# A change to a kernel

A Trainium2 kernel in Tile. Each change is traced through the code before it is run; then its result is given, and at the end why.

## The inputs

From the reference program:

~~~python
D_MODEL = 1024
BATCH = 1
SEQ = 512
DEPTH = 2
N_MIXERS = 2
N_S5_LAYERS = (DEPTH + 1) // 2
N_ATTN_LAYERS = DEPTH // 2
S5_GROUP = 16
S5_GROUPS = D_MODEL // S5_GROUP
S5_STATE = 64
S5_DT_MIN = 1e-3
S5_DT_MAX = 1e-1
S5_EIG_CLIP = -1e-4
ATTN_HEAD_DIM = 64
ATTN_HEADS = D_MODEL // (2 * ATTN_HEAD_DIM)
Q_BLOCK = 128
REL_BUCKETS = 32
REL_MAX_DIST = 128
D_FF = 2816
CONV_WIDTH = 3
NORM_EPS = 1e-6
SUBLN_EPS = 1e-5
kernel_name = "hybrid_s5_diffattn_convffn_encoder"
_drawn_inputs = setup_inputs
def setup_inputs(seed: int = 0) -> dict:
    key = jax.random.key(seed)
    ks = jax.random.split(key, 32)
    nA, nB = N_S5_LAYERS, N_ATTN_LAYERS
    G, P, C = S5_GROUPS, S5_STATE, S5_GROUP
    D, F, dh = D_MODEL, D_FF, ATTN_HEAD_DIM
    nrm = jax.random.normal
    f32 = jnp.float32
    lam_im_base = jnp.pi * jnp.arange(P, dtype=f32)
    return {
        "x": nrm(ks[0], (BATCH, SEQ, D), f32),
        "rel_bias": 0.5 * nrm(ks[1], (REL_BUCKETS, ATTN_HEADS), f32),
        "norm_mix_g": 1.0 + 0.02 * nrm(ks[2], (DEPTH, D), f32),
        "norm_ffn_g": 1.0 + 0.02 * nrm(ks[3], (DEPTH, D), f32),
        "final_norm_g": 1.0 + 0.02 * nrm(ks[4], (D,), f32),
        "s5_lambda_re": -0.5 + 0.01 * nrm(ks[5], (nA, 2, G, P), f32),
        "s5_lambda_im": lam_im_base + 0.01 * nrm(ks[6], (nA, 2, G, P), f32),
        "s5_log_step": jax.random.uniform(ks[7], (nA, 2, G), f32,
                                          minval=math.log(S5_DT_MIN), maxval=math.log(S5_DT_MAX)),
        "s5_b_re": nrm(ks[8], (nA, 2, G, P, C), f32) * (0.5 / C) ** 0.5,
        "s5_b_im": nrm(ks[9], (nA, 2, G, P, C), f32) * (0.5 / C) ** 0.5,
        "s5_c_re": nrm(ks[10], (nA, 2, G, C, P), f32) * (0.5 / P) ** 0.5,
        "s5_c_im": nrm(ks[11], (nA, 2, G, C, P), f32) * (0.5 / P) ** 0.5,
        "s5_d": nrm(ks[12], (nA, D), f32),
        "s5_glu_w": nrm(ks[13], (nA, D, D), f32) * D ** -0.5,
        "s5_glu_b": 0.01 * nrm(ks[14], (nA, D), f32),
        "attn_w_qkv": nrm(ks[15], (nB, D, 3 * D), f32) * D ** -0.5,
        "attn_lambda_q1": 0.1 * nrm(ks[16], (nB, dh), f32),
        "attn_lambda_k1": 0.1 * nrm(ks[17], (nB, dh), f32),
        "attn_lambda_q2": 0.1 * nrm(ks[18], (nB, dh), f32),
        "attn_lambda_k2": 0.1 * nrm(ks[19], (nB, dh), f32),
        "attn_subln_g": 1.0 + 0.02 * nrm(ks[20], (nB, 2 * dh), f32),
        "attn_w_o": nrm(ks[21], (nB, D, D), f32) * D ** -0.5,
        "ffn_w_up": nrm(ks[22], (DEPTH, D, 2 * F), f32) * D ** -0.5,
        "ffn_conv_w": nrm(ks[23], (DEPTH, CONV_WIDTH, 2 * F), f32) * CONV_WIDTH ** -0.5,
        "ffn_conv_b": 0.01 * nrm(ks[24], (DEPTH, 2 * F), f32),
        "ffn_w_down": nrm(ks[25], (DEPTH, F, D), f32) * F ** -0.5,
    }
def setup_inputs(seed=0):
    import zlib
    import numpy as np
    out = dict(_drawn_inputs(seed))
    spreads = {}
    factors = {'norm_ffn_g': 2.976,
     'final_norm_g': 24.284,
     's5_lambda_re': 200.0,
     's5_glu_b': 8.0,
     'attn_subln_g': 84.306,
     'ffn_conv_b': 4.931,
     's5_lambda_im': 24.32,
     's5_log_step': 25.515,
     's5_b_re': 33.728,
     's5_b_im': 33.56,
     's5_c_re': 33.704,
     's5_c_im': 33.4}
    for name, (base, spread) in spreads.items():
        noise = np.random.default_rng([zlib.crc32(name.encode()), seed]).standard_normal(out[name].shape)
        drawn = base * np.exp(spread * noise) if base else spread * noise
        out[name] = __import__('jax').numpy.asarray(drawn.astype(out[name].dtype))
    for name, factor in factors.items():
        out[name] = (out[name] * factor).astype(out[name].dtype)
    return out
~~~

## The kernel

This version passes the check below. Parts that the changes do not touch are left out, as marked.

~~~python
import math
from contextlib import ExitStack
import numpy as np
import concourse.bass as bass
import concourse.tile as tile
from concourse import mybir
from concourse._compat import with_exitstack
F32 = mybir.dt.float32
F32R = mybir.dt.float32r
I32 = mybir.dt.int32
AF = mybir.ActivationFunctionType
ALU = mybir.AluOpType
AX = mybir.AxisListType
PSUM = bass.MemoryType.PSUM
D = 1024
T = 512
NF = 22
LAMBDA_INIT = 0.8 - 0.6 * math.exp(-0.3 * 1)
EXP_C = [1.0 / math.factorial(k) for k in range(8)]
LOG2E = 1.4426950408889634
LN2_HI = 0.693359375
LN2_LO = -2.12194440e-4
MAGIC = 12582912.0
TWO_PI_1 = 6.28125
TWO_PI_2 = float(np.float32(np.round((2 * math.pi - 6.28125) * 2 ** 21) / 2 ** 21))
TWO_PI_3 = float(np.float32(2 * math.pi - 6.28125 - TWO_PI_2))
PI_CLAMP = 3.1415925
C_GLUB, C_MIX1, C_FFN0, C_FFN1, C_FIN, C_CW, C_CB, C_SUB = 0, 8, 16, 24, 32, 40, 304, 392
NVEC = 393
DBG = None
@with_exitstack
def trunk(ctx, tc, xs, xt, sp, bx, cx, sv, vec, lamv, biasw, wglu, wup, wdn, wv, wqk, wo, out):
    nc = tc.nc
    V, S, G, PE, SY = nc.vector, nc.scalar, nc.gpsimd, nc.tensor, nc.sync
    def pool(name, bufs, side=None, space=None):
        kw = dict(name=name, bufs=bufs, reuse_waits="tile")
        if side:
            kw["side"] = side
        if space:
            kw["space"] = space
        return tc.alloc_tile_pool(**kw)
    ctx.enter_context(tc.manual_schedule())
# ... lines 43 to 45 left out
    def arena(dt, shape, name):
        return ap_.tile(shape, dt, tag="A", name=name)
    u = hup.tile([128, 64, 64], F32, tag="hu", name="u")
    s5c = pool("s5c", 1, "left")
    spt = s5c.tile([128, 3, 64], F32, name="spt")
    cft = s5c.tile([128, 2, 2, 2, 32], F32, name="cft")
    prd = s5c.tile([128, 2, 2, 2, 32], F32, name="prd")
    sct = s5c.tile([128, 192], F32, name="sct")
    svt = s5c.tile([128, 64 + 16 + 16 + 128], F32, name="svt")
    ident = const.tile([128, 128], F32, name="ident")
    vect = const.tile([128, NVEC], F32, name="vect")
    izp = pool("iz", 1, "left")
    IZ = izp.tile([128, 64, 2, 2, 32], F32, name="IZ")
    syp = pool("syp", 4, "left")
    cpool = pool("cpool", 1, "right")
    cxt = cpool.tile([128, 2, 2048 + 16], F32, name="cxt")
    PR = cpool.tile([128, 8, 128], F32, name="PR")
    PI = cpool.tile([128, 8, 128], F32, name="PI")
    vs = pool("vs", 1, "right")
    bxt = arena(F32, [128, 2, 2048], "bxt")
    SY.dma_start(out=spt, in_=sp)
    SY.dma_start(out=svt, in_=sv[:, 0:224])
    for i in range(4):
        SY.dma_start(out=u[:, 16 * i:16 * i + 16], in_=xs[:, 1024 * i:1024 * i + 1024])
    SY.dma_start(out=ident, in_=sv[:, 224:352])
    SY.dma_start(out=bxt, in_=bx)
    SY.dma_start(out=cxt, in_=cx)
    SY.dma_start(out=vect, in_=vec)
    gnu = svt[:, 0:64]
    dq = svt[:, 64:80]
    dmask = svt[:, 80:96]
    bd = svt[:, 96:224]
    ones = const.tile([128, 1], F32, name="ones")
    V.memset(ones, 1.0)
    warm = s5c.tile([128, 1], F32, name="warm")
    S.activation(warm, ones, AF.Sin)
    units = [(wglu[i], 2048) for i in range(4)]
    def ffn_units(l):
        us = [(wup[l, j], 2048) for j in range(12)]
        us += [(wdn[l, m], 1408) for m in range(8)]
        us += [(wup[l, j], 2048) for j in range(12, 22)]
        us += [(wdn[l, 8 + m], 1408) for m in range(8)]
        return us
# ... lines 89 to 93 left out
    class WStream:
        def __init__(self):
            self.raw, self.hl, self.nd, self.ns, self.cur = {}, {}, 0, 0, -1
        def dma(self):
            i = self.nd
            if i < len(units):
                src, n = units[i]
                r = self.rawp.tile([128, 2048], F32, tag="raw", name=f"raw{i}")
                SY.dma_start(out=r[:, 0:n], in_=src)
                self.raw[i] = r
                self.nd += 1
        def split(self, half, parts="hl", eng=V):
            i = self.ns
            if i >= len(units):
                return
            n = units[i][1]
            if half == 0 and "h" in parts:
                self.hl[i] = (
                    self.whl.tile([128, 2048], F32R, tag="hi", name=f"hi{i}"),
                    self.whl.tile([128, 2048], F32R, tag="lo", name=f"lo{i}"),
                )
            h0, h1 = (0, n // 256 * 128) if half == 0 else (n // 256 * 128, n)
            hi, lo = self.hl[i]
            if "h" in parts:
                S.activation(hi[:, h0:h1], self.raw[i][:, h0:h1], AF.Copy)
            if "l" in parts:
                eng.tensor_tensor(lo[:, h0:h1], self.raw[i][:, h0:h1], hi[:, h0:h1].bitcast(F32), op=ALU.subtract)
                if half == 1:
                    del self.raw[i]
                    self.ns += 1
        def start(self):
            self.cur += 1
            while self.nd < min(self.cur + 3, len(units)):
                self.dma()
            return self.hl.pop(self.cur)
    ws = WStream()
    def rsqrt(dst, src, tmp, iters=3, V=V):
        V.tensor_scalar(dst.bitcast(I32), src.bitcast(I32), -0.5, 1597463007.0, op0=ALU.mult, op1=ALU.add)
        for _ in range(iters):
            V.tensor_tensor(tmp, dst, dst, op=ALU.mult)
            if V is G:
                V.tensor_tensor(tmp, tmp, src, op=ALU.mult)
                V.tensor_scalar(tmp, tmp, -0.5, 1.5, op0=ALU.mult, op1=ALU.add)
                V.tensor_tensor(dst, dst, tmp, op=ALU.mult)
                continue
            V.scalar_tensor_tensor(tmp, tmp, -0.5, src, op0=ALU.mult, op1=ALU.mult)
            V.scalar_tensor_tensor(dst, tmp, 1.5, dst, op0=ALU.add, op1=ALU.mult)
    def chains(*gens):
        live = list(gens)
        while live:
            for g in list(live):
                try:
                    next(g)
                except StopIteration:
                    live.remove(g)
# ... lines 149 to 153 left out
    def tmp(n=64):
        o = nxt[0]
        nxt[0] += n
        assert nxt[0] <= 4096
        return tsc[:, o:o + n]
    ssp = ps1.tile([128, 512], F32, tag="k", name="ssp", bufs=2)
    for i in range(4):
        S.activation(sq[:, 1024 * i:1024 * i + 1024], uf[:, 1024 * i:1024 * i + 1024], AF.Square)
    for i in range(8):
        PE.matmul(ssp, lhsT=bd, rhs=sq[:, 512 * i:512 * i + 512], start=(i == 0), stop=(i == 7))
    def gain(g0, g1):
        for gi in range(g0, g1):
            S.activation(u[:, gi], u[:, gi], AF.Copy, scale=gnu[:, gi:gi + 1])
    for c in range(3, 8):
        ug = u[:, 8 * c:8 * c + 8]
        G.tensor_tensor(ug, ug, gnu[:, 8 * c:8 * c + 8].unsqueeze(2).to_broadcast([128, 8, 64]), op=ALU.mult)
    lre, lim, lst = spt[:, 0], spt[:, 1], spt[:, 2]
    def vexp(dst, z):
# ... lines 172 to 174 left out
        V.tensor_scalar(n, z, LOG2E, MAGIC, op0=ALU.mult, op1=ALU.add)
        yield
        V.tensor_scalar(n, n, MAGIC, None, op0=ALU.subtract)
        yield
        V.scalar_tensor_tensor(r, n, -LN2_HI, z, op0=ALU.mult, op1=ALU.add)
        yield
        V.scalar_tensor_tensor(r, n, -LN2_LO, r, op0=ALU.mult, op1=ALU.add)
        yield
        V.tensor_scalar(p, r, EXP_C[7], None, op0=ALU.mult)
        yield
        for k in range(6, 0, -1):
            V.scalar_tensor_tensor(p, p, EXP_C[k], r, op0=ALU.add, op1=ALU.mult)
            yield
        V.tensor_scalar(r.bitcast(I32), n, 127.0, 8388608.0, op0=ALU.add, op1=ALU.mult)
        yield
        V.scalar_tensor_tensor(dst, p, 1.0, r, op0=ALU.add, op1=ALU.mult)
# ... lines 191 to 193 left out
    def ch_den():
        V.tensor_scalar(lre, lre, -1e-4, None, op0=ALU.min)
        yield
        V.tensor_tensor(q1, lre, lre, op=ALU.mult)
        yield
        V.tensor_tensor(q2, lim, lim, op=ALU.mult)
        yield
        V.tensor_tensor(den, q1, q2, op=ALU.add)
        yield
        V.reciprocal(den, den)
        yield
    def ch_ang():
        V.tensor_tensor(ang, step, lim, op=ALU.mult)
# ... lines 207 to 209 left out
        V.tensor_scalar(nn, nn, MAGIC, None, op0=ALU.subtract)
# ... lines 211 to 218 left out
        S.activation(sh, rr, AF.Sin, scale=0.5)
# ... lines 220 to 224 left out
        V.tensor_tensor(cs, sh, sh, op=ALU.mult)
# ... lines 226 to 228 left out
    def ch_mag():
        V.tensor_tensor(zz, step, lre, op=ALU.mult)
        yield
        yield from vexp(mag, zz)
# ... lines 233 to 235 left out
    PRh = s5c.tile([128, 9, 64], F32, name="PRh")
    PIh = s5c.tile([128, 9, 64], F32, name="PIh")
# ... lines 238 to 247 left out
        V.tensor_tensor(v[0], ar, br, op=ALU.mult)
        yield
        V.tensor_tensor(v[1], ai, bi, op=ALU.mult)
        yield
        V.tensor_tensor(v[2], ar, bi, op=ALU.mult)
        yield
        V.tensor_tensor(v[3], ai, br, op=ALU.mult)
        yield
        V.tensor_tensor(orr, v[0], v[1], op=ALU.subtract)
        yield
        V.tensor_tensor(oi, v[2], v[3], op=ALU.add)
        yield
    def pk(k, n=1):
        if n == 1:
            return PRh[:, k], PIh[:, k]
        return [x[:, k:k + 1].to_broadcast([128, n, 64]) for x in (PRh, PIh)]
# ... lines 264 to 268 left out
        V.tensor_tensor(q1, nr, lre, op=ALU.mult)
# ... lines 270 to 272 left out
        V.tensor_tensor(q2, nr, lim, op=ALU.mult)
        yield
        V.tensor_tensor(q1, q1, q3, op=ALU.add)
        yield
        V.tensor_tensor(q4, q4, q2, op=ALU.subtract)
# ... lines 278 to 283 left out
    def ch_p():
        yield from cmul(*pk(2), *pk(1), *pk(1), 1, alt=1)
        yield from cmul(*pk(4), *pk(2), *pk(2), 1, alt=1)
# ... lines 287 to 292 left out
    F = {}
    def ftab(g4):
        if g4 == 0:
            f = F[g4] = vs.tile([128, 2, 2, 8, 16], F32, name="F0")
        else:
            f = F[g4] = ps1.tile([128, 2, 2, 8, 16], F32, tag="F", name="F", bufs=2)
# ... lines 299 to 311 left out
    rst = s5c.tile([128, 64], F32, name="rst")
    def tok():
        ss, ms, rt = tmp(), tmp(), tmp()
        V.tensor_reduce(ss, ssp.rearrange("p (g j) -> p j g", j=64), axis=AX.X, op=ALU.add)
        G.tensor_scalar(ms, ss, 1.0 / D, 1e-6, op0=ALU.mult, op1=ALU.add)
        rsqrt(rst, ms, rt, V=G)
    def unorm(c):
        ub = u[:, 8 * c:8 * c + 8]
        G.tensor_tensor(ub, ub, rst.unsqueeze(1).to_broadcast([128, 8, 64]), op=ALU.mult)
    ddg = vs.tile([128, 16, 16], F32, name="ddg")
# ... lines 322 to 331 left out
    KF = syp.tile([128, 64, 16], F32, tag="yy", name="KF")
    KB = syp.tile([128, 64, 16], F32, tag="yy", name="KB")
    Xb, Yb = (bxt[:, i].rearrange("p (d c) -> p d c", c=16) for i in range(2))
    X1, X2 = (cxt[:, i, 0:2048].rearrange("p (d c) -> p d c", c=16) for i in range(2))
    def bc(x, d0):
        return x[:, d0:d0 + 8].unsqueeze(2).to_broadcast([128, 8, 8, 16])
    def kbc(tab):
        return tab.rearrange("p k d -> p d k").unsqueeze(3).to_broadcast([128, 8, 8, 16])
    W = []
    def wbuild():
        for b4 in range(4):
            wt = arena(F32, [128, 2, 16, 8, 16], f"W{b4}")
            W.append(wt)
            for hf in range(2):
                for dr in range(2):
                    d0 = dr * 64 + (2 * b4 + hf) * 8
                    dst = wt[:, dr, hf * 8:hf * 8 + 8]
                    w2 = cpool.tile([128, 8, 8, 16], F32, tag="w2", name="w2", bufs=1)
# ... lines 350 to 375 left out
    def in_mm(b, vts):
        p2, dr = divmod(b, 2)
        if b < 15:
            ips = ps1.tile([128, 4, 2, 64], F32, tag="ips", name="ips", bufs=1)
        else:
            ips = ps1.tile([128, 8, 2, 64], F32, tag="vb2", name="ips", bufs=1)[:, 0:4]
# ... lines 382 to 393 left out
    def kt(p2, kq):
        ktp = ps1.tile([128, 2, 2, 128], F32, tag="k", name="ktp", bufs=2)
        for dr in range(2):
            for q in range(2):
                PE.transpose(ktp[:, dr, q], kq[:, dr, q], ident)
        for dr, kk in ((0, KF), (1, KB)):
            S.copy(
                kk[:, p2 * 8:p2 * 8 + 8].rearrange("p (q i) c -> p q i c", q=2),
                ktp[:, dr].rearrange("p q (i c) -> p q i c", c=32)[:, :, :, 0:16],
            )
    vtt, kqs = {}, {}
    kps = None
    def vmul(b):
        p2, dr = divmod(b, 2)
        f = F[p2 // 2]
        fl = (p2 % 2) * 8
        vb = vs.tile([128, 8, 8, 16], F32, tag="vb", name="vb", bufs=4)
        V.tensor_tensor(vb, bc(Xb, dr * 64 + p2 * 8), kbc(f[:, dr, 0, :, fl:fl + 8]), op=ALU.mult)
        return vb, f[:, dr, 1, :, fl:fl + 8]
    vnext = vmul(0)
    for b in range(19):
        p2, dr = divmod(b, 2)
        if b < 16:
            d0 = dr * 64 + p2 * 8
            vb, f2 = vnext
            vb2 = ps1.tile([128, 8, 8, 16], F32, tag="vb2", name="vb2", bufs=1)
# ... lines 420 to 424 left out
        for q in range(2):
            if b < 16:
                last = b == 15 and q == 1
                vtp = ps1.tile([128, 4, 128], F32, tag="F" if last else "vtp", name="vtp", bufs=2 if last else 1)
                for i in range(4):
                    PE.transpose(vtp[:, i], vb[:, q * 4 + i].rearrange("p k c -> p (k c)"), ident)
                vt = vs.tile([128, 4, 128], F32, tag="vt", name="vt", bufs=4)
# ... lines 432 to 438 left out
        if b < 16:
            if dr == 0:
                kps = ps1.tile([128, 2, 2, 128], F32, tag="k", name="kps", bufs=2)
# ... lines 442 to 452 left out
            if dr == 1:
                kq = vs.tile([128, 2, 2, 128], F32, tag="kq", name="kq", bufs=2)
# ... lines 455 to 476 left out
    TT = tp.tile([128, 8, 64, 16], F32, name="TT")
    for t in range(8):
        SY.dma_start(out=TT[0:16 * (t + 1), t], in_=KF[16 * (7 - t):128])
# ... lines 480 to 483 left out
    acc = [s5c.tile([128, 2, 32], F32, name=f"acc{i}") for i in range(2)]
    def intra(bk):
        yp = ps2.tile([128, 4, 8, 16], F32, tag="yp", name="yp", bufs=8)
        yb[bk] = yp
        for pl in range(4):
            for e in range(2):
                gi = (bk * 4 + pl) * 2 + e
                PE.matmul(yp[64 * e:64 * e + 64, pl], lhsT=u[:, gi], rhs=TT[:, :, gi], start=(pl == 0), stop=False,
                          skip_group_check=True)
    NB, NH = 8, 6
    ys = [s5c.tile([128, 4, 8, 16], F32, name=f"ys{i}") for i in range(8 - NB)]
# ... lines 495 to 500 left out
    St = syp.tile([128, 8, 2, 2, 32], F32, tag="yy", name="St")
    V.memset(St[:, 0], 0.0)
    def out_half(bk, half, dr):
        yp = yb[bk]
        j0 = 32 * half
        for pl in range(4):
            pr = bk * 4 + pl
            for e in range(2):
                gl = (pr % 8) * 2 + e
                r0 = 64 * e + j0
                PE.matmul(yp[r0:r0 + 32, pl], lhsT=IZ[:, j0:j0 + 32, dr, e, pr], rhs=W[pr // 8][:, dr, gl],
                          start=False, stop=True, skip_group_check=True, tile_position=(0, r0))
    S.activation(warm, ones, AF.Gelu_apprx_tanh)
    def states(St, b8, dr):
        for e in range(2):
            for ri in range(2):
                src = St[64 * e:64 * e + 64, :, dr, ri]
                if dr == 0:
                    dst = IZ[64 * ri:64 * ri + 64, b8:b8 + 8, dr, e]
                else:
                    dst = IZ[64 * ri:64 * ri + 64, 56 - b8:64 - b8, dr, e]
                    src = src[:, ::-1]
                (V.tensor_copy if b8 == 56 and dr == 1 else S.copy)(dst, src)
    for s in range(64):
        sl = s % 8
        cur = St[:, sl]
        if s < 63:
            if sl == 7:
                Sn = syp.tile([128, 8, 2, 2, 32], F32, tag="yy", name="St")
# ... lines 530 to 558 left out
    ws.rawp = pool("raw", 2, "right")
    ws.whl = pool("whl", 2, "right")
    ws.dma()
    ws.dma()
    gx = [None, None]
    def ghl(m):
        i = (m % 4) * 2 + m // 4
        t = gx[i // 4]
        return t[:, i % 4, 0], t[:, i % 4, 1]
    Yt = {}
    def out_fin(bk):
        if bk >= NB:
            yb[bk] = ps2.tile([128, 4, 8, 16], F32, tag="yp", name="yp", bufs=8)
            for pl in range(4):
                pr = bk * 4 + pl
                for dr in range(2):
                    for e in range(2):
                        PE.matmul(yb[bk][64 * e:64 * e + 64, pl], lhsT=IZ[:, :, dr, e, pr],
                                  rhs=W[pr // 8][:, dr, (pr % 8) * 2 + e], start=(pl + dr == 0), stop=True,
                                  skip_group_check=True)
        else:
            if bk == 0:
                out_half(0, 1, 0)
# ... lines 582 to 585 left out
        if bk % 2 == 0:
            Yt[bk // 2] = syp.tile([128, 8, 8, 16], F32, tag="yy", name="Y")
        Y = Yt[bk // 2]
        dst = Y[:, :, (bk % 2) * 4:(bk % 2) * 4 + 4]
        src = yb.pop(bk).rearrange("p r t c -> p t r c")
        if bk >= NB:
            V.tensor_tensor(dst, src, ys[bk - NB].rearrange("p r t c -> p t r c"), op=ALU.add)
        else:
            V.tensor_copy(dst, src)
    def gelu(blk):
        Y = Yt.pop(blk)
        if blk % 2 == 0:
            gx[blk // 2] = arena(F32R, [128, 4, 2, 512], f"gx{blk}")
        for e in range(2):
            tr = ps2.tile([128, 64, 8], F32, tag="yp", name="tr", bufs=8)
            for t in range(8):
                PE.transpose(tr[:, :, t], Y[64 * e:64 * e + 64, t].rearrange("p r c -> p (r c)"),
                             ident[64 * e:64 * e + 64, 64 * e:64 * e + 64])
            gt = gtp.tile([128, 512], F32, tag="gt", name="gt")
            S.activation(gt, tr.rearrange("p j t -> p (j t)"), AF.Gelu_apprx_tanh)
            ghi, glo = ghl(e * 4 + blk)
            S.activation(ghi, gt, AF.Copy)
            V.tensor_tensor(glo, gt, ghi.bitcast(F32), op=ALU.subtract)
    gtp = pool("gt", 2, "left")
    ws.split(0, eng=G)
    ws.split(1, eng=G)
    for bk in range(8):
        out_fin(bk)
# ... lines 614 to 620 left out
    h = hup.tile([128, 8, 512], F32, tag="hu", name="h")
    for i in range(2):
        SY.dma_start(out=h[:, 4 * i:4 * i + 4], in_=xt[:, 2048 * i:2048 * i + 2048].rearrange("p (m t) -> p m t", t=512))
    ps2.release()
    syp.release()
# ... lines 626 to 629 left out
    xhi = xnp.tile([128, 8, 512], F32R, name="xhi")
    xlo = xnp.tile([128, 8, 512], F32R, name="xlo")
    psd = [None]
    def mm3(ps, wh, wl, xh, xl, first, last):
        PE.matmul(ps, lhsT=wh, rhs=xh, start=first, stop=False)
        PE.matmul(ps, lhsT=wh, rhs=xl, start=False, stop=False)
        PE.matmul(ps, lhsT=wl, rhs=xh, start=False, stop=last)
    ssum = [None]
    pend = []
    def settle():
        for f in pend:
            f()
        pend.clear()
    def norm_part(m, gcol, first, split=True):
        settle()
        if split:
            gc = vect[:, gcol + m:gcol + m + 1]
            S.activation(xhi[:, m], h[:, m], AF.Copy, scale=gc)
            pend.append(lambda: V.scalar_tensor_tensor(
                xlo[:, m], h[:, m], gc, xhi[:, m].bitcast(F32), op0=ALU.mult, op1=ALU.subtract))
        sqt = wk.tile([128, 512], F32, tag="sqt", name="sqt", bufs=2)
        S.activation(sqt, h[:, m], AF.Square)
        if first:
            ssum[0] = wk.tile([128, 512], F32, tag="ssum", name="ssum", bufs=1)
            G.tensor_copy(ssum[0], sqt)
        else:
            G.tensor_tensor(ssum[0], ssum[0], sqt, op=ALU.add)
    def rstd_stat(src, n, eps, V=V):
        st = psd[0].tile([128, 512], F32, tag="aux", name="st", bufs=1)
        for q in range(4):
            PE.matmul(st[:, q:q + 1], lhsT=src[:, 128 * q:128 * q + 128], rhs=ones, start=True, stop=True)
        t3 = wk.tile([128, 3, 4], F32, tag="t3", name="t3", bufs=2)
        if V is G:
            S.activation(t3[:, 0], st[:, 0:4], AF.Copy, bias=eps, scale=1.0 / n)
        else:
            V.tensor_scalar(t3[:, 0], st[:, 0:4], 1.0 / n, eps, op0=ALU.mult, op1=ALU.add)
        rsqrt(t3[:, 1], t3[:, 0], t3[:, 2], V=V)
        return t3[:, 1]
    def rstd_bcast(rt, n):
        rp = psd[0].tile([128, 512], F32, tag="aux", name="rp", bufs=1)
        for q in range(4):
            PE.matmul(rp[:, 128 * q:128 * q + 128], lhsT=rt[:, q:q + 1].to_broadcast([128, 128]), rhs=ident,
                      start=True, stop=True)
        rb = wk.tile([128, 512], F32, tag="rb" if n == D else "ssum", name="rb", bufs=1)
        S.copy(rb, rp)
        return rb
    psd[0] = pool("ps3", 1, space=PSUM)
    gl = pool("glu", 1, "left")
    lamt = gl.tile([128, 4, 64], F32, name="lamt")
    S.dma_start(out=lamt, in_=lamv)
    lt = gl.tile([128, 2, 64], F32, name="lt")
    lsum = gl.tile([128, 4], F32, name="lsum")
# ... lines 682 to 685 left out
    nlam = const.tile([128, 1], F32, name="nlam")
    V.tensor_tensor(nlam, lsum[:, 3:4], lsum[:, 2:3], op=ALU.subtract)
    V.tensor_scalar(nlam, nlam, -LAMBDA_INIT, None, op0=ALU.add)
    gsub = const.tile([128, 1], F32, name="gsub")
    V.tensor_scalar(gsub, vect[:, C_SUB:C_SUB + 1], 1.0 - LAMBDA_INIT, None, op0=ALU.mult)
    hb = gl.tile([128, 8], F32, name="hb")
    V.tensor_scalar(hb, vect[:, C_GLUB:C_GLUB + 8], 0.5, None, op0=ALU.mult)
    korder = [0, 4, 1, 5, 2, 6, 3, 7]
    gsum = []
    def gate_sum(m):
        gsum.append(gl.tile([128, 512], F32, tag="gs", name="gs", bufs=2))
        G.tensor_tensor(gsum[-1], *(x.bitcast(F32) for x in ghl(m)), op=ALU.add)
    gate_sum(0)
    for un in range(4):
        wh, wl = ws.start()
        for ml in range(2):
            m = 2 * un + ml
            ws.split(ml, "h")
            gs = gsum.pop()
            if m < 7:
                gate_sum(m + 1)
            ps = psd[0].tile([128, 512], F32, tag="mm", name="ps", bufs=6)
            for ki, k in enumerate(korder):
                ghi, glo = ghl(k)
                o = (ml * 8 + k) * 128
                mm3(ps, wh[:, o:o + 128], wl[:, o:o + 128], ghi, glo, ki == 0, ki == 7)
            th = gl.tile([128, 512], F32, tag="th", name="th", bufs=2)
            S.activation(th, ps, AF.Tanh, bias=hb[:, m:m + 1], scale=0.5)
            ws.split(ml, "l")
            V.scalar_tensor_tensor(th, th, 1.0, gs, op0=ALU.add, op1=ALU.mult)
            V.scalar_tensor_tensor(h[:, m], th, 0.5, h[:, m], op0=ALU.mult, op1=ALU.add)
            norm_part(m, C_FFN0, m == 0)
    if DBG:
        SY.dma_start(out=DBG["h1"], in_=h.rearrange("p m t -> p (m t)"))
    gl.release()
    settle()
    def ffn(l, next_gcol):
        fp = pool(f"ffn{l}", 1, "left")
        tpb = [fp.tile([128, 514], F32, name=f"tpb{i}") for i in range(4)]
        for t in tpb:
            G.memset(t[:, 0:514:513], 0.0)
        _, rb = None, None
        acts = {}
        state = {"rb": None, "slot": None, "nt": 0}
        later = []
        def evac(j, gv, ps):
            tb = tpb[state["nt"] % 4]
            state["nt"] += 1
            c = gv * NF + j
            cw = [vect[:, C_CW + (l * 3 + i) * 44 + c:C_CW + (l * 3 + i) * 44 + c + 1] for i in range(3)]
            cb = vect[:, C_CB + l * 44 + c:C_CB + l * 44 + c + 1]
            V.tensor_tensor(tb[:, 1:513], ps, state["rb"], op=ALU.mult)
            acc = fp.tile([128, 512], F32, tag="acc", name="acc", bufs=4)
            S.activation(acc, tb[:, 1:513], AF.Identity, bias=cb, scale=cw[1])
            flush()
            later.append(lambda: conv(j, gv, tb, cw, acc))
        def conv(j, gv, tb, cw, acc):
            V.scalar_tensor_tensor(acc, tb[:, 0:512], cw[0], acc, op0=ALU.mult, op1=ALU.add)
            V.scalar_tensor_tensor(acc, tb[:, 2:514], cw[2], acc, op0=ALU.mult, op1=ALU.add)
            if gv == 0:
                S.activation(acc, acc, AF.Silu)
                state["gate"] = acc
                return
            a0 = state["gate"]
            if j % 4 == 0:
                state["slot"] = arena(F32R, [128, 4, 2, 512], f"act{l}_{j}")
            hi, lo = (state["slot"][:, j % 4, i] for i in range(2))
            V.tensor_tensor(a0, a0, acc, op=ALU.mult)
            S.activation(hi, a0, AF.Copy)
            later.append(lambda: V.tensor_tensor(lo, a0, hi.bitcast(F32), op=ALU.subtract))
            acts[j] = (hi, lo)
        def flush():
            todo = later[:]
            later.clear()
            for f in todo:
                f()
        def upmm(w, gv, k, ps):
            o = (gv * 8 + k) * 128
            mm3(ps, w[0][:, o:o + 128], w[1][:, o:o + 128], xhi[:, k], xlo[:, k], k == 0, k == 7)
        def up(j):
            w = ws.start()
            if j == 0:
                ws.split(0)
                pss = [psd[0].tile([128, 512], F32, tag="mm", name="ps", bufs=6) for _ in range(2)]
                for k in range(8):
                    for gv in range(2):
                        upmm(w, gv, k, pss[gv])
                ws.split(1)
                state["first"] = pss, rstd_stat(ssum[0], D, 1e-6)
                return
            for gv in range(2):
                ws.split(gv, "h")
                ps = psd[0].tile([128, 512], F32, tag="mm", name="ps", bufs=6)
                for k in range(8):
                    upmm(w, gv, k, ps)
                    if j == 1 and gv == 0 and k == 5:
                        ws.split(0, "l")
                        pss, rt = state["first"]
                        state["rb"] = rstd_bcast(rt, D)
                        evac(0, 0, pss[0])
                        evac(0, 1, pss[1])
                evac(j, gv, ps)
                if j > 1 or gv == 1:
                    ws.split(gv, "l")
        def down(hf):
            flush()
            for m in range(8 if hf == 0 or l == 0 else 6):
                wh, wl = ws.start()
                if m == 0:
                    flush()
                ws.split(0)
                ws.split(1)
                ps = psd[0].tile([128, 512], F32, tag="mm", name="ps", bufs=6)
                for k in range(11):
                    ah, al = acts[hf * 11 + k]
                    mm3(ps, wh[:, k * 128:k * 128 + 128], wl[:, k * 128:k * 128 + 128], ah, al, k == 0, k == 10)
                V.tensor_tensor(h[:, m], ps, h[:, m], op=ALU.add)
                if hf == 1 and l == 0:
                    norm_part(m, next_gcol, m == 0)
                elif hf == 1:
                    norm_part(m, next_gcol, m == 0, False)
                    S.activation(hg[:, m], h[:, m], AF.Copy, scale=vect[:, next_gcol + m:next_gcol + m + 1])
        def finish():
            w = {}
            st = psd[0].tile([128, 512], F32, tag="aux", name="st", bufs=1)
            sq = {}
            gc = [vect[:, next_gcol + m:next_gcol + m + 1] for m in range(8)]
            def stat(c, src, first, last):
                for q in range(2 * c, 2 * c + 2):
                    PE.matmul(st[:, q:q + 1], lhsT=src(q), rhs=ones, start=first and q == 0, stop=last,
                              skip_group_check=True)
            def newton(c):
                stat(c, lambda q: sq[c][:, 128 * (q % 2):128 * (q % 2) + 128], False, True)
                t3 = sq["t", c] = wk.tile([128, 3, 4], F32, tag="t3", name="t3", bufs=2)[:, :, 0:2]
                V.tensor_scalar(t3[:, 0], st[:, 2 * c:2 * c + 2], 1.0 / D, 1e-6, op0=ALU.mult, op1=ALU.add)
                rsqrt(t3[:, 1], t3[:, 0], t3[:, 2])
            def scale(c):
                cs = slice(256 * c, 256 * c + 256)
                rp = psd[0].tile([128, 512], F32, tag="mm", name="rp", bufs=6)[:, 0:256]
                for q in range(2):
                    PE.matmul(rp[:, 128 * q:128 * q + 128], lhsT=sq["t", c][:, 1, q:q + 1].to_broadcast([128, 128]),
                              rhs=ident, start=True, stop=True)
                if c == 0:
                    rb = wk.tile([128, 512], F32, tag="rb", name="rb", bufs=1)[:, 0:256]
                    S.copy(rb, rp)
                for m in (0, 1, 5, 2, 3, 6, 4, 7) if c == 0 else range(8):
                    if m == 7:
                        V.scalar_tensor_tensor(hg[:, m, cs], h[:, m, cs], gc[m], rp, op0=ALU.mult, op1=ALU.mult)
                    elif c == 0 and m in (5, 6):
                        G.tensor_tensor(hg[:, m, cs], hg[:, m, cs], rb, op=ALU.mult)
                    else:
                        V.tensor_tensor(hg[:, m, cs], hg[:, m, cs], rp, op=ALU.mult)
                for i, (a, b) in enumerate(((0, 2), (2, 4), (4, 6), (6, 7), (7, 8)) if c else ((0, 2), (2, 4), (4, 6), (6, 8))):
                    (S if c and i % 2 else SY).dma_start(out=outv[:, a:b, cs], in_=hg[:, a:b, cs])
            for c in range(2):
                cs = slice(256 * c, 256 * c + 256)
                for m in (6, 7):
                    if c == 0:
                        w[m] = ws.start()
                        if m == 6:
                            ws.split(0)
                            ws.split(1)
                            settle()
                    wh, wl = w[m]
                    ps = psd[0].tile([128, 512], F32, tag="mm", name="ps", bufs=6)[:, 0:256]
                    for k in range(11):
                        ah, al = acts[11 + k]
                        mm3(ps, wh[:, k * 128:k * 128 + 128], wl[:, k * 128:k * 128 + 128], ah[:, cs], al[:, cs],
                            k == 0, k == 10)
                        if m == 7 and k == 8:
                            stat(c, lambda q: ssum[0][:, 128 * q:128 * q + 128], True, False)
                        if c == 1 and m == 6 and k == 4:
                            newton(0)
                        if c == 1 and m == 7 and k == 4:
                            scale(0)
                    V.tensor_tensor(h[:, m, cs], ps, h[:, m, cs], op=ALU.add)
                    sq[c] = wk.tile([128, 512], F32, tag="sqt", name="sqt", bufs=2)[:, 0:256]
                    S.activation(sq[c], h[:, m, cs], AF.Square)
                    if m == 6:
                        G.tensor_tensor(ssum[0][:, cs], ssum[0][:, cs], sq[c], op=ALU.add)
                        S.activation(hg[:, m, cs], h[:, m, cs], AF.Copy, scale=gc[m])
            newton(1)
            scale(1)
        for j in range(12):
            up(j)
        down(0)
        for j in range(12, 22):
            up(j)
        down(1)
        if l == 1:
            finish()
        settle()
        fp.release()
    ffn(0, C_MIX1)
    psd[0].release()
    if DBG:
        SY.dma_start(out=DBG["h2"], in_=h.rearrange("p m t -> p (m t)"))
    at = pool("attn", 1, "left")
    psd[0] = pool("ps4", 1, space=PSUM)
    def bank(tag, name):
        return psd[0].tile([128, 512], F32, tag=tag, name=name, bufs={"sc": 3, "tr": 1, "pj": 2, "pv": 1, "aux": 1}[tag])
    vsl = [arena(F32R, [128, 4, 2, 512], f"v{i}") for i in range(2)]
    for eh in range(2):
        vps = [bank(t, "vps") for t in (("sc", "sc", "sc", "tr"), ("pj", "pj", "pv", "sc"))[eh]]
        for un in range(4):
            wh, wl = ws.start()
            ws.split(0)
            ws.split(1)
            for kl in range(2):
                k = un * 2 + kl
                for q in range(4):
                    xh, xl = xhi[:, k, 128 * q:128 * q + 128], xlo[:, k, 128 * q:128 * q + 128]
                    wk_h, wk_l = wh[:, kl * 512:kl * 512 + 512], wl[:, kl * 512:kl * 512 + 512]
                    PE.matmul(vps[q], lhsT=xh, rhs=wk_h, start=(k == 0), stop=False)
                    PE.matmul(vps[q], lhsT=xh, rhs=wk_l, start=False, stop=False)
                    PE.matmul(vps[q], lhsT=xl, rhs=wk_h, start=False, stop=(k == 7))
            if eh == 0 and un == 1:
                rtok = rstd_stat(ssum[0], D, 1e-6)
                rtk = const.tile([128, 4], F32, name="rtk")
                V.tensor_copy(rtk, rtok)
            if eh == 0 and un == 2:
                rbt = rstd_bcast(rtk, D)
        for q in range(4):
            hi, lo = vsl[eh][:, q, 0], vsl[eh][:, q, 1]
            S.activation(hi, vps[q], AF.Copy, scale=rtk[:, q:q + 1])
            V.scalar_tensor_tensor(lo, vps[q], rtk[:, q:q + 1], hi.bitcast(F32), op0=ALU.mult, op1=ALU.subtract)
    qk = {}
    post = []
    hold = []
    def flush():
        for f in post:
            f()
        post[:] = hold
        hold.clear()
    def proj(hd, which):
        st = {}
        def evac(ps):
            if which == 0:
                qk[hd] = at.tile([128, 5, 512], F32R, tag="qk", name="qkt", bufs=2)
            tq = wk.tile([128, 512], F32, tag="sqt", name="tq", bufs=2)
            V.scalar_tensor_tensor(tq, ps, 0.125 if which == 0 else 1.0, rbt, op0=ALU.mult, op1=ALU.mult)
            t = qk[hd]
            rows = (slice(0, 64), slice(64, 128))
            for c in range(2):
                S.activation(t[rows[c], 2 * which + c], tq[rows[c]], AF.Copy)
            for c in range(2):
                V.tensor_tensor(t[rows[1 - c], c] if which == 0 else t[rows[c], 4], tq[rows[c]],
                                t[rows[c], 2 * which + c].bitcast(F32), op=ALU.subtract)
            if which == 1:
                for c in range(2):
                    S.activation(t[rows[1 - c], 2 + c], tq[rows[c]], AF.Copy)
        def part(k0):
            def f():
                if k0 == 0:
                    st["w"] = ws.start()
                    st["ps"] = bank("pj", "pj")
                if k0 % 4 == 0:
                    ws.split(k0 // 4, eng=G)
                wh, wl = st["w"]
                for k in range(k0, k0 + 2):
                    mm3(st["ps"], wh[:, k * 128:k * 128 + 128], wl[:, k * 128:k * 128 + 128], xhi[:, k], xlo[:, k],
                        k == 0, k == 7)
                if k0 == 6:
                    (hold if which == 0 and hd > 1 else post).append(lambda: evac(st["ps"]))
            return f
        return [part(k0) for k0 in (0, 2, 4, 6)]
    ot = {}
    wop = {}
    def owt(hf, m):
        un = 2 * hf + m // 4
        if un not in wop:
            wop[un] = ws.start()
        return wop[un]
    def osum(hf, m, ps, ks):
        wh, wl = owt(hf, m)
        for k in ks:
            o = ((m % 4) * 4 + k) * 128
            mm3(ps, wh[:, o:o + 128], wl[:, o:o + 128], ot[hf][:, k, 0], ot[hf][:, k, 1], k == 0, k == 3)
    def oadd(hf, m, ps, first=False):
        V.tensor_tensor(h[:, m], ps, h[:, m], op=ALU.add)
        if hf == 1:
            norm_part(m, C_FFN1, first)
    def ofull(hf, m):
        def f():
            ps = bank("pj", "po")
            osum(hf, m, ps, range(4))
            oadd(hf, m, ps)
            if m % 2 == 0:
                ws.split(m % 4 // 2)
        return f
    sc, mxs, pds, biases = {}, {}, {}, {}
    def load_bias(hd):
        biases[hd] = at.tile([128, 896], F32, tag="bias", name="bias", bufs=2)
        SY.dma_start(out=biases[hd], in_=biasw[hd])
    def scores(i):
        hd, q = divmod(i, 4)
        t = qk[hd]
        mx = mxs[i] = at.tile([128, 8], F32, tag="mx", name="mx", bufs=4)
        pss = [bank("sc", "sc") for _ in range(2)]
        for c in range(2):
            PE.matmul(pss[c], lhsT=t[:, c, 128 * q:128 * q + 128], rhs=t[:, 2 + c], start=True, stop=False)
        for c in range(2):
            r = slice(64 * c, 64 * c + 64)
            PE.matmul(pss[c], lhsT=t[r, c, 128 * q:128 * q + 128], rhs=t[r, 4], start=False, stop=True)
        sc[i] = []
        for c in range(2):
            s = at.tile([128, 512], F32, tag=f"s{c}", name="s", bufs=3 - c)
            V.tensor_tensor_reduce(s, pss[c], biases[hd][:, 384 - 128 * q:896 - 128 * q], op0=ALU.add, op1=ALU.max,
                                   scale=1.0, scalar=-3.0e38, accum_out=mx[:, c:c + 1])
            sc[i].append(s)
        V.tensor_scalar(mx[:, 2:4], mx[:, 0:2], -1.0, None, op0=ALU.mult)
    def expo(i):
        mx = mxs[i]
        for c in range(2):
            S.activation(sc[i][c], sc[i][c], AF.Exp, bias=mx[:, 2 + c:3 + c], accum_out=mx[:, 4 + c:5 + c])
    def norm1(i):
        mx = mxs[i]
        V.reciprocal(mx[:, 6:8], mx[:, 4:6])
        V.tensor_tensor(mx[:, 7:8], mx[:, 7:8], nlam, op=ALU.mult)
        S.activation(sc[i][1], sc[i][1], AF.Copy, scale=mx[:, 7:8])
    def norm2(i):
        s0, s1 = sc.pop(i)
        V.scalar_tensor_tensor(s0, s0, mxs.pop(i)[:, 6:7], s1, op0=ALU.mult, op1=ALU.add)
        pds[i] = s0
    ptt = arena(F32R, [128, 4, 2, 512], "pt")
    def transp(i):
        pd = pds.pop(i)
        q = i % 4
        ps = bank("tr", "ptp").rearrange("p (k t) -> p k t", t=128)
        for kt in range(4):
            PE.transpose(ps[:, kt], pd[:, 128 * kt:128 * kt + 128], ident)
        hi, lo = ptt[:, :, 0, 128 * q:128 * q + 128], ptt[:, :, 1, 128 * q:128 * q + 128]
        S.activation(hi, ps, AF.Copy)
        return lambda: V.tensor_tensor(lo, ps, hi.bitcast(F32), op=ALU.subtract)
    pvs = {}
    def pv(hd):
        ps = bank("pv", "pvp")
        for kt in range(4):
            c0 = 128 * (hd % 4)
            vh, vl = (vsl[hd // 4][:, kt, i, c0:c0 + 128] for i in range(2))
            mm3(ps, vh, vl, ptt[:, kt, 0], ptt[:, kt, 1], kt == 0, kt == 3)
        sqt = wk.tile([128, 512], F32, tag="sqt", name="sqt", bufs=2)
        S.activation(sqt, ps, AF.Square)
        pvs[hd] = (ps, sqt)
    def sub1(hd, eng=G):
        pvs[hd] += (rstd_stat(pvs[hd][1], 128, 1e-5, eng),)
    def sub2(hd):
        ps, _, rt = pvs.pop(hd)
        rb = rstd_bcast(rt, 128)
        pvs[hd] = (ps, rb)
    def sub3(hd):
        ps, rb = pvs.pop(hd)
        tq = wk.tile([128, 512], F32, tag="sqt", name="tq", bufs=2)
        V.scalar_tensor_tensor(tq, ps, gsub, rb, op0=ALU.mult, op1=ALU.mult)
        if hd % 4 == 0:
            ot[hd // 4] = arena(F32R, [128, 4, 2, 512], f"o{hd}")
        o = ot[hd // 4]
        S.activation(o[:, hd % 4, 0], tq, AF.Copy)
        post.insert(0, lambda: V.tensor_tensor(o[:, hd % 4, 1], tq, o[:, hd % 4, 0].bitcast(F32), op=ALU.subtract))
    load_bias(0)
    load_bias(1)
    for f in proj(0, 0) + proj(0, 1):
        f()
        flush()
    flush()
    fill = []
    for hd in range(1, 8):
        fill += proj(hd, 0) + proj(hd, 1)
    fill += [ofull(0, m) for m in range(8)]
    fill = fill[::-1]
    def fl(n=1):
        for _ in range(n):
            if fill:
                fill.pop()()
    fl(4)
    for i in range(32):
        hd, q = divmod(i, 4)
        if q == 0 and 0 < hd < 7:
            load_bias(hd + 1)
        if i >= 9 and q == 1:
            sub3((i - 9) // 4)
        if i >= 1:
            norm1(i - 1)
        scores(i)
        late = i >= 6 and i % 4 == 2
        lo = transp(i - 2) if i >= 2 and not late else None
        if late:
            pv((i - 6) // 4)
        expo(i)
        if lo:
            lo()
        if i >= 1:
            norm2(i - 1)
        if late:
            transp(i - 2)()
        flush()
        if i < 26:
            fl()
        if i >= 8 and q == 0:
            sub2((i - 8) // 4)
        fl()
        if late:
            sub1((i - 6) // 4)
    sub2(6)
    norm1(31)
    pp = {}
    def part(m, tag):
        pp[m] = bank(tag, "po")
        osum(1, m, pp[m], range(3))
    fl()
    lo = transp(30)
    lo()
    norm2(31)
    sub3(6)
    flush()
    fl()
    part(0, "sc")
    transp(31)()
    ws.split(0)
    ws.split(1)
    part(1, "sc")
    pv(7)
    part(2, "sc")
    sub1(7, V)
    part(3, "tr")
    sub2(7)
    part(4, "pj")
    sub3(7)
    flush()
    for n, m in enumerate(range(8)):
        if m not in pp:
            part(m, ("pj", "pv", "sc")[m - 5])
        osum(1, m, pp[m], [3])
        oadd(1, m, pp[m], n == 0)
        if m == 3:
            ws.split(0, "h")
            ws.split(1, "h")
            ws.split(0, "l")
        elif m == 4:
            ws.split(1, "l")
    settle()
    if DBG:
        SY.dma_start(out=DBG["h3"], in_=h.rearrange("p m t -> p (m t)"))
    at.release()
    psd[0].release()
    psd[0] = pool("ps5", 1, space=PSUM)
    fin = pool("fin", 1, "left")
    hg = fin.tile([128, 8, 512], F32, name="hg")
    outv = out.rearrange("p (m t) -> p m t", t=512)
    ffn(1, C_FIN)
    if DBG:
        SY.dma_start(out=DBG["h4"], in_=h.rearrange("p m t -> p (m t)"))
    psd[0].release()
    fin.release()
    wk.release()
    xnp.release()
    ws.whl.release()
    ws.rawp.release()
    ap_.release()
    hup.release()
    const.release()
def _buckets():
    rel = np.arange(-511, 512)
    n = np.abs(rel)
    nf = np.maximum(n, 1).astype(np.float32)
    large = 8 + (np.log(nf / np.float32(8)) / np.float32(math.log(128 / 8)) * np.float32(8)).astype(np.int32)
    large = np.minimum(large, 15)
    return np.where(rel > 0, 16, 0) + np.where(n < 8, n, large)
def _layout(i):
# ... lines 1155 to 1160 left out
    def dgp(v):
        return v.reshape(2, 2, 32, 64).transpose(0, 3, 2, 1).reshape(128, 64)
    ls = np.broadcast_to(a["s5_log_step"][0][:, :, None], (2, 64, 64))
    r["sp"] = f(np.stack([dgp(a["s5_lambda_re"][0]), dgp(a["s5_lambda_im"][0]), dgp(ls)], 1))
    def bl(v):
        return v.reshape(2, 2, 32, 64, 16).transpose(3, 0, 2, 1, 4).reshape(64, 2048)
    def cl(v):
        return v.reshape(2, 2, 32, 16, 64).transpose(4, 0, 2, 1, 3).reshape(64, 2048)
# ... lines 1169 to 1177 left out
    sv[:, 0:64] = np.tile(gn, (8, 1))
# ... lines 1179 to 1181 left out
    sv[:, 64:80] = dqv.reshape(128, 16)
    sv[:, 80:96] = (np.arange(128)[:, None] % 32 == np.arange(16)[None])
    sv[:, 96:224] = (np.arange(128)[:, None] // 16 == np.arange(128)[None] // 16)
    sv[:, 224:352] = np.eye(128, dtype=np.float32)
    r["sv"] = sv
    vec = np.zeros((128, NVEC), np.float32)
    def cols(v):
        return v.reshape(-1, 128).T
# ... lines 1190 to 1198 left out
    lam = np.stack([a["attn_lambda_q1"][0], a["attn_lambda_k1"][0], a["attn_lambda_q2"][0], a["attn_lambda_k2"][0]])
    r["lamv"] = f(np.broadcast_to(lam[None], (128, 4, 64)))
    tbl = a["rel_bias"][_buckets()]
    idx = np.clip(np.arange(896)[None] - 384 - np.arange(128)[:, None] + 511, 0, 1022)
    r["biasw"] = f(tbl[idx].transpose(2, 0, 1))
    w = a["s5_glu_w"][0].reshape(8, 128, 4, 2, 128)
# ... lines 1205 to 1217 left out
_ORDER = ["xs", "xt", "sp", "bx", "cx", "sv", "vec", "lamv", "biasw", "wglu", "wup", "wdn", "wv", "wqk", "wo"]
def kernel(**inputs):
    import concourse.bacc as _bacc
    from concourse.bass_utils import run_bass_kernel_spmd as _run
    arrays = _layout(inputs)
    nc = _bacc.Bacc("TRN2", target_bir_lowering=False, num_devices=1)
    args = [nc.dram_tensor(n, arrays[n].shape, F32, kind="ExternalInput").ap() for n in _ORDER]
    o = nc.dram_tensor("out", (128, 4096), F32, kind="ExternalOutput").ap()
    with tile.TileContext(nc) as tc:
        trunk(tc, *args, o)
    r = _run(nc, [arrays], core_ids=[0])
    y = np.asarray(r.results[0]["out"])
    return np.ascontiguousarray(y.reshape(128, 8, 512).transpose(2, 1, 0).reshape(1, T, D))
~~~

## The check

Each version is built for the chip and then run in the instruction-level simulator with its race detector on. The run must end, and the outputs must be finite and agree with the reference within bounds. A version can fail by a data race, a semaphore race, a deadlock, NaN or inf, wrong values, a read of memory that it has not written, or a refusal by the build. The simulator fills memory that was never written with NaN and refuses most reads of bytes that still belong to an earlier tile. Tile gives a tile its slot at its first write; tiles of one tag take their slots in the order in which the code first writes them, while other ready work may be reordered; a deadlock over slots is found when the kernel is built.

## Change 1, to the kernel above

~~~diff
--- before.py
+++ after.py
@@ -933,7 +933,7 @@
                                 t[rows[c], 2 * which + c].bitcast(F32), op=ALU.subtract)
             if which == 1:
                 for c in range(2):
-                    S.activation(t[rows[1 - c], 2 + c], tq[rows[c]], AF.Copy)
+                    G.dma_start(out=t[rows[1 - c], 2 + c], in_=t[rows[c], 2 + c])
         def part(k0):
             def f():
                 if k0 == 0:
@@ -1079,8 +1079,7 @@
         if late:
             transp(i - 2)()
         flush()
-        if i < 26:
-            fl()
+        fl((3, 2, 0, 3)[q] - 1 if i < 26 else 0)
         if i >= 8 and q == 0:
             sub2((i - 8) // 4)
         fl()
~~~

### Trace

1. The hunks, in the diff's order.
 - Hunk 1, `evac` in `proj`, `which == 1`: two ScalarE copies from `tq` become two `G.dma_start` from `t[rows[c], 2 + c]` to `t[rows[1 - c], 2 + c]`. This touches SBUF tag `qk` (F32R, 2 slots) and the Pool DMA queue.
 - Hunk 2, main loop: `if i < 26: fl()` becomes `fl((3, 2, 0, 3)[q] - 1 if i < 26 else 0)`. It moves the `fill` parts, and with them PSUM tag `pj` (2 slots), the weight stream, `post` and `hold`.

2. Does the DMA move the right bytes? For c=0 the source is rows 0..63 of plane 2, written by `S.activation(t[rows[c], 2 * which + c], tq[rows[c]], AF.Copy)` with which=1. The destination is rows 64..127 of plane 2. For c=1, plane 3 goes the other way. Both planes are full before `scores` reads `rhs=t[:, 2 + c]`. The source is already rounded, so a second conversion keeps the value.

3. Is the DMA legal? The Trainium skill's DMA page says a float32r destination always casts and that casting needs SWDGE. `G.dma_start` is that path. Both sides are SBUF, with 64 rows of 512 contiguous elements, and source and destination rows do not overlap. The subtract into plane 4 only reads the source plane. Tile tracks the tile accesses and waits on the DMA's full completion, so step 2's read in `scores` is ordered.

4. How many parts does each trip pop? The conditional covers the whole `... - 1`. The first call pops 2, 1, none (`range(-1)`), 2 for q=0..3, and the later bare `fl()` adds 1. Per trip that is 3, 2, 1, 3, or 9 per head against 8 before. Starting from `fl(4)`, the totals after i=0..8 are 7, 9, 10, 13, 16, 18, 19, 22, 25.

5. Do the later `ofull` parts run before `ot[0]` is complete? There are 56 projection parts. The total after i=22 is 55, so i=23 takes parts 56, 57, 58, which include `ofull(0,0)` and `ofull(0,1)`. `sub3(3)` runs at i=21 and its low half is written by that trip's `flush()`. The data is there. In the loop the weight units keep their order because every split and start there sits inside the same fill sequence. This place holds.

6. Can `evac(hd,1)` run before `evac(hd,0)` creates `qk[hd]`? The two closing parts are 4 apart and a trip pops at most 3, so they fall in different trips. The held closure has reached `post` by then and runs first. For head 2, part 12 is at i=3 and part 16 at i=4, and both evacs run in order at flush 5. `qk[0]` was last read by `scores(3)`. That closes.

7. Does `pj` keep to two live tiles? Parts 17..20 are `proj(3,0)`, 21..24 are `proj(3,1)`, and 25 opens `proj(4,0)`. Each opening does `st["ps"] = bank("pj", "pj")`, and `bank` gives `"pj": 2`. Head 2 first: part 12 is at i=3, held, moved to `post` by flush 4, and evacuated at flush 5. Part 17 comes at i=5 after that flush, so it fits.
 Head 3: part 20 is popped at i=7 after flush 7 and goes to `hold`. Flush 8 only moves it (`post[:] = hold`). Trip 8 then pops 23 and 24, runs `sub2(0)`, and the bare `fl()` pops 25. `evac` for (3,0) runs only in flush 9.

8. What does part 25 meet? The two `pj` slots hold (3,0), still unread, and (3,1), whose evac also waits for flush 9. The first matmul of (4,0) needs a slot whose releasing read, `V.scalar_tensor_tensor(tq, ps, ...)`, is written later. In code order VectorE first has `scores(9)`'s reductions, which need PE matmuls placed after part 25's. So PE waits for VectorE, which waits for PE. Before the change part 20 was at i=7 and part 25 at i=10, after flush 9, so the old pace avoided this.

9. Could reordering break the cycle? The kernel enters `tc.manual_schedule()`, which points to the written order being kept. If the scheduler moved `scores(9)`'s matmuls and `transp(7)`'s transposes ahead of part 25 the slot could be freed, but the printed lines give no such licence. Other heads need no trace after this one.

10. Weighing: the DMA copies look legal and ordered. The pacing gives 9 parts per head and asks for a third `pj` tile at i=8 with both slots held by reads that come only at i=9. The forecast is a slot deadlock, most likely found at build. The residual doubt is how far the scheduler may reorder.

Verdict before the run: it deadlocks (chance of passing: 10 in 100).

### Result

The version deadlocked.

~~~text
DeadlockException: Deadlock detected!
Tile pj_5775 (needed by I-5780, InstMatmult from kernel.py::634) is waiting for a slot of tag 'pj' (without tag= or offset=, a tile's tag is its name) of pool 'ps4' (bufs=2); all of that tag's slots are held by pj_5590, pj_5708.
Tile raw61_5936 (needed by I-5937, InstDMACopy from kernel.py::102) is waiting for a slot of tag 'raw' of pool 'raw' (bufs=2); all of that tag's slots are held by raw59_5706, raw60_5773.
If the tiles on a line above must be live at the same time, raise bufs= for their tag or give some of them another tag.
  line 1225, in kernel: with tile.TileContext(nc) as tc:
~~~

## Trying a fix

Step 8 found it: `pj_5590` and `pj_5708` fit (3,0) and (3,1), `pj_5775` fits part 25; the `raw61` line is likely a consequence. The unconditional `fl()` makes the table's 0 into 1. A repair must skip that pop, restoring 8 parts per head.

~~~diff
--- before.py
+++ after.py
@@ -1083,5 +1083,6 @@
         if i >= 8 and q == 0:
             sub2((i - 8) // 4)
-        fl()
+        if q != 2 or i >= 26:
+            fl()
         if late:
             sub1((i - 6) // 4)
~~~

Trips now pop 3, 2, 0, 3, so part 25 comes at i=9, after flush 9 has read (3,0); only (3,1) is then live beside it, and the pattern repeats every 8 parts. `evac(hd,1)` still runs two trips before its head's first `scores`. The total reaches 63 after i=31, and the next `fl()` takes part 64. The remaining risk is the two copies by DMA, whose run the deadlock hid; they look ordered and exact. Chance of passing: 88 in 100.

The patched version passed the check.

The run confirms that 8 parts a head with none at q=2 frees the slot; the DMA copies ran with it, untested alone and not run on a chip. The patch cures the fault for the check, giving up only the part popped at q=2 before i=26. "A repair must skip that pop" is too strong: a table `(2, 2, 1, 3)` would also give 8 per head, though no run tried it.

## Why change 1 failed

The rule that decides the case comes from the code and the message: a tag with two slots holds two live tiles, and its tiles are first written in the written order. A third can be first written only after a read that frees one of the two, here the first, and `hold` delays that read by one more flush. Here that read stands on VectorE behind the reductions of `scores(9)`, whose matmuls stand on TensorE behind part 25, so neither engine can go on. Before the change, steady pacing put flush 9 ahead of part 25 at i=10, which protected the same lines.

On a chip. The build stops while the instructions are being ordered, so no program exists and nothing reaches a chip.

The trace in hindsight. The forecast was right, and steps 7 and 8 decided it. Recounting confirms step 4's totals and step 8's old places of parts 20 and 25. Step 9 rested on a reading of `tc.manual_schedule()`; the message settles that doubt, since no reordering freed the slot. The DMA copies of steps 2 and 3 were not the reported fault: the build stopped before they could run in the failing version, and they stand unchanged in the patched version, which passed.

To carry over. When a change alters how many queued parts a loop trip pops, count for each tag how many tiles are first written before the deferred reads that free the earlier ones are issued, adding any extra flush that a `hold` list costs. Where the count exceeds the slots and the written order is kept, as under `tc.manual_schedule()`, ask whether the freeing read must wait for work that stands behind the new tile's first write; if it must, the slots deadlock.
